# A change to a kernel

A Trainium2 kernel in raw Bass. Each change is traced through the code before it is run; then its result is given, and at the end why.

## The inputs

From the reference program:

~~~python
D_MODEL = 1024
BATCH = 1
SEQ = 1024
DEPTH = 2
GRID_W = 64
CTX_LEN = 256
EPS = 1e-6
NEG = -1e30
Q_BLOCK = 128
ROPE_DIM = 64
ROPE_THETA = 10000.0
A_HEADS = 8
A_KV_HEADS = 2
A_HEAD_DIM = ROPE_DIM
A_WINDOW = 128
B_HEADS = 4
B_HEAD_DIM = ROPE_DIM
C_HEADS = 4
C_Q_RANK = 256
C_KV_RANK = 128
C_NOPE_DIM = 128
C_ROPE_DIM = ROPE_DIM
C_V_DIM = 128
D_HEADS = 8
D_HEAD_DIM = 64
D_WIN_ROWS = 8
D_WIN_COLS = 16
MIX_EVEN = A_HEADS * A_HEAD_DIM + B_HEADS * 2 * B_HEAD_DIM
MIX_ODD = C_HEADS * C_V_DIM + D_HEADS * D_HEAD_DIM
EVEN_SPLITS = (A_HEADS * A_HEAD_DIM, A_KV_HEADS * A_HEAD_DIM, A_KV_HEADS * A_HEAD_DIM, B_HEADS * 2 * B_HEAD_DIM, B_HEADS * 2 * B_HEAD_DIM, B_HEADS * 2 * B_HEAD_DIM, MIX_EVEN)
ODD_SPLITS = (C_Q_RANK, C_KV_RANK, C_ROPE_DIM, D_HEADS * D_HEAD_DIM, D_HEADS * D_HEAD_DIM, D_HEADS * D_HEAD_DIM, MIX_ODD)
IN_EVEN = sum(EVEN_SPLITS)
IN_ODD = sum(ODD_SPLITS)
DEPTH_2 = 1
PLE_DIM = 256
HEAD_DIM = 64
ATTN_WIDTH = D_MODEL // 2
SSM_GROUP = 16
def setup_inputs(seed=0):
    out = dict(first_inputs(seed))
    for name, value in second_inputs(seed + 1).items():
        if name != "x":
            out[name + "_2"] = value
    return out
def setup_inputs(seed=0):
    import zlib
    import numpy as np
    out = dict(_drawn_inputs(seed))
    spreads = {}
    factors = {'ev_norm_g': 8.0,
     'ev_b_ada': 3.395,
     'ev_a_sink': 8.0,
     'ev_b_lambda': 8.0,
     'ev_b_subln_g': 8.0,
     'od_norm_g': 8.0,
     'od_b_ada': 4.978,
     'od_c_q_norm_g': 8.0,
     'od_c_kv_norm_g': 8.0,
     'od_d_rpb': 8.0,
     'final_norm_g': 3.056,
     'mix_norm_2': 8.0,
     'q_norm_2': 8.0,
     'k_norm_2': 8.0,
     'lambda_re_2': 64.0,
     'lambda_im_2': 55.016,
     'log_dt_2': 57.976,
     'b_re_2': 64.0,
     'b_im_2': 64.0,
     'c_re_2': 64.0,
     'c_im_2': 64.0,
     'b_glu_2': 40.836,
     'ple_norm_2': 64.0,
     'p_2': 2.893,
     'w_ple_gate_2': 4.329,
     'w_ple_proj_2': 2.895}
    for name, (base, spread) in spreads.items():
        noise = np.random.default_rng([zlib.crc32(name.encode()), seed]).standard_normal(out[name].shape)
        drawn = base * np.exp(spread * noise) if base else spread * noise
        out[name] = jnp.asarray(drawn.astype(out[name].dtype))
    for name, factor in factors.items():
        out[name] = (out[name] * factor).astype(out[name].dtype)
    return out
~~~

## The kernel

This version passes the check below. Parts that the changes do not touch are left out, as marked.

~~~python
import math
from contextlib import ExitStack
import numpy as np
import concourse.bass as bass
from concourse import mybir
F32 = mybir.dt.float32
ACT = mybir.ActivationFunctionType
ALU = mybir.AluOpType
AX_X = mybir.AxisListType.X
P = 128
D = 1024
KC = D // P
S = 1024
L = 256
NT = S // P
NTC = (S + L) // P
EPS = 1e-6
MASKED = -3e30
HD = 64
# ... lines 20 to 26 left out
def shape_constants():
# ... lines 28 to 31 left out
    ang = np.concatenate([ar, ar, ac, ac], -1).astype(np.float32)
    cos, sin = np.cos(ang).astype(np.float32), np.sin(ang).astype(np.float32)
    sign = np.where((np.arange(64) % 32) < 16, -1.0, 1.0).astype(np.float32)
    lay = lambda a: np.ascontiguousarray(a.reshape(NT, P, 64).transpose(1, 0, 2)).reshape(P, NT * 64)
# ... lines 36 to 42 stand in the diff
    first_row = np.clip(q_row - 4, 0, 8)
    key = np.arange(P)[None]
    row_ok = (key // 8 >= first_row) & (key // 8 < first_row + 8)
    x = 8 * (np.arange(384)[None] // P) + np.arange(384)[None] % 8
    col_ok = (x - 8 - q_col >= -8) & (x - 8 - q_col < 8)
    add = lambda ok: np.where(ok, 0.0, MASKED)
# ... lines 49 to 61 left out
class Ring:
    def __init__(self, tensor, banks, full, drained):
        self.tensor, self.banks, self.full, self.drained = tensor, banks, full, drained
        self.side, self.count, self.total = [], [], {side: 0 for side in drained}
# ... lines 66 to 70 left out
    def bank(self, f):
        return self.tensor[:, self.banks[f % len(self.banks)], :]
    def wait_free(self, eng, f):
        if f >= len(self.banks):
            self.wait_drained(eng, f - len(self.banks))
    def wait_full(self, eng, f):
        eng.wait_ge(self.full, f + 1)
    def wait_drained(self, eng, f):
        eng.wait_ge(self.drained[self.side[f]], self.count[f])
    def written(self, ins):
        ins.then_inc(self.full, 1)
    def consumed(self, ins, f):
        ins.then_inc(self.drained[self.side[f]], 1)
def build(nc, io, out):
    x, ctx_in = io["x"][0], io["ctx"][0]
    ctx = ExitStack()
    with ctx:
        def sb(name, n, dt=F32):
            return ctx.enter_context(nc.sbuf_tensor(name, [P, n], dt))
        def sem(name):
            return ctx.enter_context(nc.semaphore(name))
# ... lines 92 to 115 left out
        RP = sb("RP", 7168)
        RX = sb("RX", 3 * 1024)
# ... lines 118 to 123 left out
        RM = sb("RM", 1024)
# ... lines 125 to 127 left out
        hT3 = hT[:, :].rearrange("p (k t) -> p k t", k=KC)
# ... lines 129 to 134 left out
        psum = ctx.enter_context(nc.psum_tensor("psum", [P, 8, 512], F32))
# ... lines 136 to 139 left out
        main = Ring(psum, [0, 1, 2, 3, 4], sem("main_full"), {"act": sem("main_read_act"), "dve": sem("main_read_dve"), "context": sem("main_context_read")})
# ... lines 141 to 173 left out
        s_table = sem("bias_tables_step")
        s_tables = sem("bias_tables_ready")
# ... lines 176 to 181 stand in the diff
        s_rec = sem("pair_reciprocals_ready")
        s_gated = sem("columns_gated")
# ... lines 184 to 257 left out
        def new_weights(src, k, ncols, slot=None):
# ... lines 259 to 265 left out
        def kview(ap):
            return ap.rearrange("(k p) c -> p k c", p=P)
# ... lines 268 to 277 left out
        def plan_ada_chunk(a):
            j = len(a["w"]) + (0 if a["part"] == "cols" else 4)
            step = {"n": None, "fill": None, "turned": []}
            if len(a["w"]) < a["chunks"]:
                first = a["layer"] == 0 and a["part"] == "cols"
# ... lines 283 to 298 left out
        def plan_groups(tiles, gain, modulated, by_columns=False):
# ... lines 300 to 302 left out
                g = {"tiles": tiles[at:at + n], "first": xn_count[0] + at, "after": None, "gain": gain, "mod": modulated,
                     "j": 1 if tiles[at] >= NT else 0, "by_columns": by_columns, "fills": [None] * KC, "planned": 0, "side": None}
# ... lines 305 to 322 left out
            r = {"kind": "norm", "tiles": [{"t": t, "x": new_x(), "rq": new_rms(), "xn": xn_count[0] + i}
                                           for i, t in enumerate(tiles)], "groups": gs, "jobs": jobs}
# ... lines 325 to 329 left out
        def plan_proj(src, k, ncols, kind, tiles, dst, side="dve", turns=0, lhs=None, gain=None, y=None, turned_by=None,
                      back=False, hooks=None, jobs={}, needs={}, w=None, beside=None, beside_at={}, ahead=None, ahead_at=None):
            n = new_weights(src, k, ncols) if w is None else w
            r = {"kind": kind, "w": n, "dst": dst, "turns": turns, "lhs": lhs or "h", "gain": gain, "y": y, "tiles": [],
                 "back": back}
            for at, t in enumerate(tiles):
                j = {"t": t, "m": main.new(side), "hook": None, "jobs": jobs.get(at, []), "needs": needs.get(at)}
                if hooks and t in hooks:
                    j["hook"] = hooks[t]
                    number_hook(hooks[t])
                number_turns(j["jobs"])
                j["ahead"] = ahead if at == ahead_at else None
                if j["ahead"]:
                    for pc in ahead["pieces"]:
                        pc["rings"], pc["m"] = [main, main], [None, None]
                    if kind == "rope_part":
                        last_piece = ahead["pieces"][-1]
                        last_piece["rings"][1], last_piece["m"][1] = turn, turn.new("dve")
                if turns:
                    who = turned_by or "act"
                    if who == "both":
                        who = "act" if t % 2 else "dve"
                    j["f"] = turn.new(who)
                    j["st"] = new_stage(j["f"])
                if kind in ("latent_in", "qknorm"):
                    j["rq"] = new_rms()
                r["tiles"].append(j)
                weights[n]["last"] = j["m"]
                j["beside"] = []
                for t_b in beside_at.get(at, ()):
                    j["beside"].append({"t": t_b, "m": main.new("act")})
                    weights[beside["w"]]["last"] = j["beside"][-1]["m"]
                if j["ahead"]:
                    for pc in ahead["pieces"]:
                        for lane in range(2):
                            if pc["m"][lane] is None:
                                pc["m"][lane] = main.new("dve")
            r["beside"], r["ahead"], r["ahead_at"] = beside, ahead, ahead_at
            return r
        seven_slabs = [0]
        row_pairs = [0]
        def new_slab(n, pieces):
            seven_slabs[0] += 1
            return {"n": n, "w": w_buf(n), "pieces": pieces, "ready": 4 * seven_slabs[0]}
# ... lines 374 to 385 stand in the diff
                q[name] = main.new("act" if name == "p1" else "dve")
            if slab["n"] is not None:
                weights[slab["n"]]["last"] = q["p3"]
            return q
        def plan_crossed(srcs, dsts, columns, rows_at, first_at):
# ... lines 391 to 396 left out
            for i, n in enumerate(ws):
                for b in range(2):
                    block = [w_buf(n)[:, :, 256 * b + P * j:256 * b + P * j + P] for j in range(2)]
                    view = rows_at[2 * i + b].rearrange("p (i k t) -> p i k t", i=4, k=4)
# ... lines 401 to 408 left out
        def number_scores_ahead(u):
            for pc in u["pieces"]:
                pc["rings"] = [main, main]
                pc["m"] = [None, None]
# ... lines 413 to 424 stand in the diff
                if turns:
                    j["f"] = turn.new(turned_by or ("act" if j["t"] % 2 else "dve"))
                    j["st"] = new_stage(j["f"])
            if kind == "gate":
                first = len(y_free)
# ... lines 430 to 435 left out
                r["tiles"].append(j)
            for t in tiles[plain::2]:
# ... lines 438 to 440 left out
                if ahead and t == tiles[-2]:
                    for u in ahead:
# ... lines 443 to 449 stand in the diff
                number_turn(b)
                number_turn(a)
                r["seven"].append(q)
                r["tiles"] += [a, b]
            if kind == "gate":
                y_free[first:] = [(s_stage, j["st"] + 1) for j in r["tiles"]]
# ... lines 456 to 458 left out
        def plan_across(src, dst, columns, sums_at, first_at, y, inverse, context, back, ahead=()):
# ... lines 460 to 466 left out
            for b in range(2):
                block = [w_buf(n)[:, :, 256 * b + P * j:256 * b + P * j + P] for j in range(2)]
                at = 2048 * (row_pairs[0] % 2)
                view = sums_at[:, at:at + 2048].rearrange("p (i k t) -> p i k t", i=4, k=4)
# ... lines 471 to 495 left out
        def plan_direct(src, k, blocks, ntok, dst, rhs="h"):
# ... lines 497 to 502 left out
                    weights[n]["last"] = m
# ... lines 504 to 509 stand in the diff
                u["at"], u["g"] = at, pair_count[0]
                pair_count[0] += 1
                if u["first"]:
# ... lines 513 to 516 left out
                if kind not in ACROSS:
                    divided[0] += 1
# ... lines 519 to 524 stand in the diff
                    tiles = [x for x in tiles if x[0] == 0]
                cuts = list(range(len(tiles) % 4 if kind == "diff" else 0, len(tiles), 4))
# ... lines 527 to 530 left out
                if kind == "diff":
                    if tiles[8:]:
                        halves = [turn.new("act"), turn.new("act")]
                        u["turns"].append({"ring": turn, "c": chunk_count[0], "tiles": tiles[:8], "halves": halves, "f": halves[1],
                                           "end": chunk_count[0] + 2, "home": 0})
                        chunk_count[0] += 2
                    u["turns"].append({"ring": turn, "c": chunk_count[0], "tiles": tiles[-2:], "f": turn.new("act"),
                                       "end": chunk_count[0] + 2, "home": 1})
# ... lines 539 to 542 left out
                        u["turns"].append({"ring": ring, "tiles": tiles[at:at + w], "end": chunk_count[0] + 2,
                                           "home": RP[:, 5120 + P * at:5120 + P * (at + w)] if at < 16 else RS[:, 1536:2048]})
# ... lines 545 to 548 left out
                    ch = {"ring": turn, "c": chunk_count[0], "tiles": tiles[cuts[c]:cuts[c + 1]], "end": chunk_count[0] + 1}
# ... lines 550 to 631 left out
            r = {"kind": kind, "w": ws, "yT": yT, "src": src, "dst": dst, "tiles": [], "groups": gs, "gated_here": False,
                 "jobs": planned([(place, gs[g], n) for place, g, n in schedule]), "pairs_out": [],
                 "slabs": [new_slab(n, p) for n, p in zip(ws, pieces)]}
            for i, t in enumerate(tiles):
                r["tiles"].append({"t": t, "m": [None, None], "x": new_x(), "xn": xn_count[0] + i, "rq": None, "rq2": None, "at": i,
                                   "turned": None})
            def turn_later(i):
                r["tiles"][i]["turned"] = turn.new("act")
# ... lines 640 to 646 left out
                pair = {"at": p, "tiles": r["tiles"][2 * p:2 * p + 2], "quads": [None, None]}
                r["pairs_out"].append(pair)
                for name in ("rq", "rq2") if kind == "final" else ("rq",):
                    for j in pair["tiles"]:
# ... lines 651 to 656 left out
                        for i, j in enumerate(pair["tiles"]):
# ... lines 658 to 670 left out
        stages = []
        with_ctx, tokens = list(range(NTC)), list(range(NT))
# ... lines 673 to 691 left out
            r["tiles"] = [{"t": t, "m": main.new("dve"), "hook": None, "jobs": jobs.get(t, []), "now": now.get(t, []),
                           "needs": {4: gs[1], 8: gs[2]}.get(t)} for t in tiles]
            for j in r["tiles"]:
# ... lines 695 to 697 left out
                    r["tiles"][i]["f"] = turn.new("act")
                    r["tiles"][i]["st"] = new_stage(r["tiles"][i]["f"])
                if j["t"] >= 4:
                    number_turns(j["jobs"])
            weights[n]["last"] = r["tiles"][-1]["m"]
# ... lines 703 to 708 left out
        def full_pieces(k0, w):
            return [{"at": at, "k0": k0 + at, "w": min(512, w - at), "add": None} for at in range(0, w, 512)]
# ... lines 711 to 718 left out
            return local + [{"at": at, "k0": S, "w": L, "add": None}], tiles
        pairs = []
# ... lines 721 to 732 left out
        pairs = []
        for t in with_ctx:
            k0 = 0 if t < NT else S
            for h in range(4):
                pairs.append({"t": t, "hp": h, "first": h == 0, "last": h == 3, "pieces": short_first(k0, S + L - k0),
                              "key_tiles": list(range(k0 // P, NTC)),
# ... lines 739 to 747 left out
        at = lambda home, *cs: [home[:, c:c + 1024] for c in cs]
# ... lines 749 to 757 left out
            def at(p):
                v = hT3[:, :, S:S + L] if p == 1 else y[:, :, 256 * (p - 2):256 * (p - 1)]
                v = v.rearrange("p (k h) (q t) -> p h q k t", h=2, q=2)
                return [v[:, i // 2, i % 2] for i in range(4)]
# ... lines 762 to 780 left out
        pairs = []
# ... lines 782 to 784 left out
                              "key_tiles": list(range(NTC)),
# ... lines 786 to 811 left out
        pairs = []
        for hp in range(4):
# ... lines 814 to 822 left out
        at = lambda home, *cs: [home[:, c:c + 1024] for c in cs]
# ... lines 824 to 833 left out
        gs[1]["side"] = "act"
        turns_mix = planned([(2, gs[1], 4), (3, gs[1], 4)])
        w2 = io["w_in_2"][0]
# ... lines 837 to 864 stand in the diff
        for q in dilated_queries["seven"][:2]:
            q["rows"]["after"] = (q["rows"]["ready"] - 1) % 2
        att_dil = plan_pairs("dilated", pairs, HD ** -0.5)
# ... lines 868 to 884 left out
        for _ in range(4):
            ssm["send"].append((main.new("dve"), main.new("dve")))
            plan_gate()
        for _ in range(4):
# ... lines 889 to 894 left out
        for _ in range(4):
# ... lines 896 to 911 left out
        ple = {"kind": "ple", "w": [], "tiles": [], "pairs_ple": [], "slabs": [], "order": []}
# ... lines 913 to 917 left out
        ple["tiles"] = [{"t": t, "x": new_x(), "fg": [None, None], "fp": [None, None], "jobs": [[], []]} for t in tokens]
        for p in range(4):
            pair = {"at": p, "tiles": ple["tiles"][2 * p:2 * p + 2], "quads": [None, None]}
# ... lines 921 to 925 left out
                    for i, j in enumerate(pair["tiles"]):
# ... lines 927 to 934 left out
                        pair["tiles"][i]["fp"][c] = main.new("dve")
# ... lines 936 to 940 left out
        for i, st in enumerate(stages):
            if st["kind"] == "across":
                gated_until[next(s["kind"] for s in stages[i:] if s["kind"] in ("gated", "final"))] = st["gated"]
        block = ctx.enter_context(nc.Block())
# ... lines 945 to 949 left out
            if i < out_even["tiles"][0]["x"]:
# ... lines 951 to 970 left out
        def pair_slot(st, u, lane):
            kind = st["kind"]
            i = 2 * ((u["at"] + 1) % 2 if kind == "latent" else u["at"] % 3) + lane
            if kind in ("window", "grid"):
                return RP[:, 848 * i:848 * i + 848]
# ... lines 976 to 981 stand in the diff
            return RS[:, 1024 * (c % 2):1024 * (c % 2) + 512]
        pad_zero = RM[:, 384:756]
# ... lines 984 to 992 left out
                    for j in s["tiles"]:
# ... lines 994 to 1007 left out
        last_norm = all_stages[1]["tiles"][-1]["xn"]
        row_m = RM[:, 0:1024]
        bank_o = psum[:, 7, :]
        def pair_turned(c):
            return RP[:, 5120 + c % 4 * 512:5632 + c % 4 * 512]
# ... lines 1013 to 1021 left out
            v = RP[:, at:at + P * len(ch["tiles"])].rearrange("p (i q) -> p i q", q=P)
# ... lines 1023 to 1032 left out
        def inverse_rows(st):
            if st["kind"] == "window":
                return RQ[0:8 * NTC, 16208:16208 + P]
            return gate[0:8 * NT, 1088:1088 + P]
        def pair_block(st, b):
            if st["kind"] == "grid":
                return RQ[:, 14336 + 1024 * (b % 2):15360 + 1024 * (b % 2)]
            return YR[:, (b % 2) * 512:(b % 2 + 1) * 512]
        def normed_out(g, k, src):
            t0, n = g["tiles"][0] * P, len(g["tiles"]) * P
# ... lines 1043 to 1088 left out
        def _(sp):
# ... lines 1090 to 1114 left out
            for n, (i, c) in enumerate(ple["order"]):
                j = ple["tiles"][i]
                half = slice(512 * c, 512 * c + 512)
# ... lines 1118 to 1120 left out
                sp.wait_ge(s_final[r], 32 * len(range(r, len(ple["tiles"]), 4)))
        @block.gpsimd
        def _(gp):
# ... lines 1124 to 1137 left out
                    turn.wait_full(gp, out_mix["tiles"][i - 3]["turned"])
# ... lines 1139 to 1161 left out
            for si, st in enumerate(stages):
                k = st["kind"]
                if k == "norm":
                    for j in st["tiles"]:
# ... lines 1166 to 1174 left out
                    for i, name in enumerate(("c_re_2", "c_im_2")):
                        c4 = io[name][0].rearrange("(h r t) c n -> h t r c n", h=2, t=2)
                        for half in range(2):
                            for two in range(2):
                                gp.dma_start(c_ordered[i, half, :, :, two, :], c4[half, two]).then_inc(s_order, 16)
# ... lines 1180 to 1182 left out
                elif k == "ssm_prep":
                    turn.wait_drained(gp, prep["wt"][-1])
                    gp.dma_start(end_weights, RP[:, 0:4096]).then_inc(s_kept[0], 16)
                    gp.wait_ge(s_ca, 1)
                    gp.dma_start(out_weights[0], RQ[:, 8192:10496]).then_inc(s_kept[1], 16)
                    gp.dma_start(out_weights[1], RP[:, 4096:6400]).then_inc(s_kept[1], 16)
# ... lines 1189 to 1192 left out
                    for i in [q["rows"]["after"] for q in dilated_queries["seven"][:2]]:
                        gp.dma_start(rotations[:, 2048 * i:2048 * i + 2048], RP[:, 2048 * i:2048 * i + 2048]).then_inc(s_kept[3 + i], 16)
                elif k in PAIRS:
                    ps = st["pairs"]
                    if k == "grid":
                        gp.wait_ge(s_mod, 4)
# ... lines 1199 to 1204 stand in the diff
                            gp.dma_start(rpb_rows[8 * r:8 * r + 8, :].rearrange("p (h n) -> p h n", h=2), src).then_inc(s_raw, 16)
                    def table_step(ins):
# ... lines 1207 to 1209 left out
                    def build_tables(hp):
                        gp.wait_ge(s_raw, 256 * (hp + 1))
                        if hp >= 2:
                            main.wait_drained(gp, ps[8 * (hp - 2) + 7]["pieces"][-1]["m"][1])
                        gp.wait_ge(s_table, table_step(gp.tensor_scalar(rpb_rows, rpb_rows, HD ** 0.5, None, ALU.mult)))
# ... lines 1215 to 1225 left out
                    def sink_columns(u):
# ... lines 1227 to 1232 left out
                        gp.tensor_scalar(slots[:, 2 * (u["at"] % 3):2 * (u["at"] % 3) + 2, u["w"]],
                                         sink[:, 2 * u["hp"]:2 * u["hp"] + 2], 1.0, None, ALU.mult).then_inc(s_sink, 1)
                    if k == "grid":
# ... lines 1236 to 1238 left out
                        gp.dma_start(RM[:, 0:512], io["k_mask_grid"]).then_inc(s_mask, 16)
# ... lines 1240 to 1298 left out
                    for j in st["tiles"]:
# ... lines 1300 to 1324 left out
                    ts = st["tiles"]
# ... lines 1326 to 1340 left out
                elif k == "ssm":
# ... lines 1342 to 1391 left out
                    gp.dma_start(wglu, kview(io["w_glu_2"][0])).then_inc(s_wglu, 16)
# ... lines 1393 to 1400 left out
                    load_y_and_gate(out_mix["tiles"][0])
                    gp.dma_start(p_nat, io["p_2"][0, 0].rearrange("(t p) c -> p t c", p=P)).then_inc(s_p, 16)
                    store_gate(st["gates"][12])
                    for j in out_mix["tiles"][1:3]:
                        load_y_and_gate(j)
                    gp.dma_start(w_proj, kview(io["w_ple_proj_2"][0])).then_inc(s_pw, 16)
# ... lines 1407 to 1409 left out
                    ts = st["tiles"]
                    for i, j in enumerate(ts):
                        if i < 4:
                            gp.wait_ge(s_xn, out_mix["tiles"][4 + i]["xn"] + 1)
# ... lines 1414 to 1417 left out
        def _(pe):
            def lhs_of(kind, t, k):
                if kind == "h":
# ... lines 1421 to 1426 stand in the diff
                turn.wait_drained(pe, g["fills"][-2])
            def turn_groups(jobs):
                for g, k in jobs:
                    if k == 0:
                        pe.wait_ge(s_xn, g["first"] + len(g["tiles"]))
                    f = g["fills"][k]
                    turn.wait_free(pe, f)
                    for i in range(len(g["tiles"])):
# ... lines 1435 to 1439 left out
            copied = []
            unturned = None
            carried = []
            def settle(fills=pending):
                for ring, f in fills:
                    ring.wait_drained(pe, f)
                fills.clear()
            def turn_stage(st, j):
# ... lines 1448 to 1452 left out
                turn.written(last)
            def seven_products(p, spots):
                slab, rows = p["slab"], p["rows"]
# ... lines 1456 to 1465 stand in the diff
                spots(0)
                pe.wait_ge(s_weight_sums, slab["ready"])
                pe.wait_ge(s_row_sums, rows["ready"])
# ... lines 1469 to 1475 left out
            def turn_product(j):
# ... lines 1477 to 1479 left out
                for b in range(4):
# ... lines 1481 to 1486 stand in the diff
                        for lane in lanes:
                            (q, kk), f, ring = u["qk"][i][lane], pc["m"][lane], pc["rings"][lane]
# ... lines 1489 to 1528 left out
            def modulation(a, c):
# ... lines 1530 to 1542 left out
                if step["turned"]:
                    part = mod_part(c - 1)
# ... lines 1545 to 1593 left out
                for j in st["tiles"][:4]:
# ... lines 1595 to 1599 left out
                    for j in st["tiles"][:2]:
# ... lines 1601 to 1604 left out
                    for j in st["tiles"][2:4]:
# ... lines 1606 to 1636 left out
            for si, st in enumerate(stages):
# ... lines 1638 to 1838 left out
                elif k in PAIRS:
# ... lines 1840 to 1845 left out
                    def turn_chunk(u, ch):
# ... lines 1847 to 1849 left out
                            pe.wait_ge(s_pexp, 2 * u["g"] + 1 + max(x[0] for x in ch["tiles"]))
                        ring = ch["ring"]
# ... lines 1852 to 1861 stand in the diff
                            return
                        ring.wait_free(pe, ch["f"])
                        for i, (lane, at, _) in enumerate(ch["tiles"]):
# ... lines 1865 to 1871 stand in the diff
                        for ch in u["turns"][chunks]:
                            for f in ch.get("halves", [ch["f"]]):
                                ch["ring"].wait_drained(pe, f)
                            for i, (lane, at, kt) in enumerate(ch["tiles"]):
                                if k == "latent":
                                    p_t = ch["home"][:, i * P:(i + 1) * P]
                                elif k == "diff":
                                    p_t = turned_diff(u, ch)[:, i * P:(i + 1) * P]
                                else:
                                    p_t = pair_turned(ch["c"] + i // 4)[:, i % 4 * P:(i % 4 + 1) * P]
                                vc = u["vc"][lane]
                                first, final = at == 0, at == n_last * P
# ... lines 1884 to 1889 left out
                            last.then_inc(s_chunk, 2)
                    def turn_back(u):
                        pe.wait_ge(s_ot, u["g"] + 1)
# ... lines 1893 to 3072 left out
        def _(act):
# ... lines 3074 to 3107 left out
            def turned(st, j):
# ... lines 3109 to 3111 left out
                tok = slice(t * P, (t + 1) * P)
# ... lines 3113 to 3118 left out
                else:
# ... lines 3120 to 3122 left out
                    if st["lhs"] == "h8":
                        o = o[:, :, t:S:8]
# ... lines 3125 to 3130 stand in the diff
                        last = fn(o, src, ACT.Copy, scale=subg)
                    elif st["gain"] is not None:
                        last = fn(o, src, ACT.Copy, scale=qkg[:, st["gain"]:st["gain"] + 1])
# ... lines 3134 to 3202 left out
            for si, st in enumerate(stages):
# ... lines 3204 to 3238 left out
                elif k in ("gated", "final", "plain"):
# ... lines 3240 to 3252 left out
                    def out_rows(pair):
                        for name in ("rq", "rq2") if k == "final" else ("rq",):
                            for j in pair["tiles"]:
                                first = k == "final" and name == "rq"
# ... lines 3257 to 3378 left out
                elif k in PAIRS:
# ... lines 3380 to 3394 left out
                    def turned_chunks(u, chunks):
                        for ch in chunks:
# ... lines 3397 to 3405 left out
                            if k == "diff":
                                free = before_last(ps, u, ch)
                                if free is not None:
                                    act.wait_ge(s_chunk, free)
# ... lines 3410 to 3420 left out
                            if k == "latent":
                                f = ch["halves"][0]
                                ring.wait_full(act, f)
                                if u["at"]:
                                    act.wait_ge(s_chunk, ps[u["at"] - 1]["turns"][u["turns"].index(ch)]["end"])
# ... lines 3426 to 3431 left out
                            if ch["c"] >= 4:
                                act.wait_ge(s_chunk, ch["c"] - 3)
                            n = len(ch["tiles"]) * P
                            ring.consumed(fn(pair_turned(ch["c"])[:, 0:n], ring.bank(ch["f"])[:, 0:n], ACT.Copy), ch["f"])
                    def pair_outputs(u):
                        if k == "latent":
                            return
                        act.wait_ge(s_chunk, u["turns"][-1]["end"])
# ... lines 3440 to 3445 stand in the diff
                        if k == "diff":
                            n = 4 * u["t"] + u["hp"]
                            square = fn(temp[:, P * u["hp"]:P * u["hp"] + P], bank_o[:, 0:P], ACT.Square,
# ... lines 3449 to 3451 left out
                            fn(pair_block(st, u["block"])[:, u["y"]:u["y"] + P], bank_o[:, 0:P], ACT.Copy,
                               scale=recips[:, u["at"] % 3, 0:1]).then_inc(s_ot, 1)
# ... lines 3454 to 3456 left out
                        fn(pair_out(u["g"]), bank_o[:, 0:P], ACT.Copy).then_inc(s_ot, 1)
# ... lines 3458 to 3472 left out
                    if k in HALVES:
# ... lines 3474 to 3481 left out
                        pair_outputs(ps[-1])
                        if k in ACROSS:
# ... lines 3484 to 3490 stand in the diff
                        for nxt in ps[i + 1:i + 2]:
                            for lane in range(2):
# ... lines 3493 to 3554 left out
def kernel(**inputs):
# ... lines 3556 to 3559 left out
    for name, a in list(inputs.items()) + list(shape_constants().items()):
        a = np.ascontiguousarray(a)
        arrays[f"in_{name}"] = a
        io[name] = nc.dram_tensor(f"in_{name}", a.shape, mybir.dt.from_np(a.dtype), kind="ExternalInput").ap()
# ... lines 3564 to 3567 left out
~~~

## The check

Each version is built for the chip and then run in the instruction-level simulator with its race detector on. The run must end, and the outputs must be finite and agree with the reference within bounds. A version can fail by a data race, a semaphore race, a deadlock, NaN or inf, wrong values, a read of memory that it has not written, or a refusal by the build. The simulator fills memory that was never written with NaN and refuses most reads of bytes that still belong to an earlier tile. The race detector takes semaphore waits and drains, with what follows from them, as order. Queue order serves between TensorE's matmuls and transposes, except in the row-tile case below; on another engine it does not order a compute instruction's write after an earlier compute instruction's read, whatever the distance. It also counts as data races, when nothing orders them, two engines on one PSUM bank and 32-partition quadrant, reads included; two matmuls from different row tiles of one tiling mode into one bank and quadrant; and two Pool instructions in which different Q7 cores both read or both write the same 16 partitions, the cores being counted from each operand's start partition. A wait on an engine's compute instruction covers its earlier compute instructions. Most reads of SBUF or PSUM bytes last written under another tensor's name are refused, padding included.

## Change 1, to the kernel above

~~~diff
--- before.py
+++ after.py
@@ -36,7 +36,11 @@
     by_columns = lambda a: a.reshape(16, 8, 8, 64).transpose(1, 0, 2, 3).reshape(S, 64)
     p = np.arange(P)[:, None]
     window = np.where(np.abs(np.arange(384)[None] - P - p) <= 128, 0.0, MASKED)
-    delta = p - (np.arange(1024)[None] - 7 * P)
+    in_class, query_class, query_in_class = np.arange(P)[None] % 32, p // 32, p % 32
+    query = 4 * query_in_class + query_class
+    near = lambda tiles: P * tiles + query - (4 * in_class + np.arange(P)[None] // 32)
+    far = lambda tiles: P * tiles + 4 * (query_in_class - np.arange(32)[None])
+    delta = np.concatenate([far(n) for n in (7, 6, 5, 4, 3, 2)] + [near(n) for n in (1, 0, 2, 1, 0)], 1)
     mult = dilated_multiplicity(delta)
     dilated = np.where(mult > 0, np.log(np.maximum(mult, 1.0)) * HD ** 0.5, MASKED)
     q_row, q_col = p // 8, p % 8
@@ -176,6 +180,7 @@
         s_sink = sem("sink_columns_ready")
         s_pexp = sem("pair_probabilities_ready")
         s_chunk = sem("pair_values_chunk_summed")
+        s_far = [sem(f"far_values{i}_gathered") for i in range(2)]
         s_context_gate = sem("context_gate_silu_ready")
         s_context_sum = sem("context_gate_summed")
         s_ot = sem("pair_outputs_copied")
@@ -374,12 +379,12 @@
         def new_columns(w, pieces):
             seven_slabs[0] += 1
             return {"n": None, "w": w, "pieces": pieces, "ready": 4 * seven_slabs[0]}
-        def new_rows(src, a, b, view):
+        def new_rows(src, a, b, view, in_classes=False):
             row_pairs[0] += 1
             def at(t):
                 v = src[:, :, t * P:(t + 1) * P] if src is not None else t
                 return v if isinstance(v, tuple) else (v[:, 0:4, :], v[:, 4:8, :])
-            return {"a": at(a), "b": at(b), "ready": row_pairs[0], "view": view}
+            return {"a": at(a), "b": at(b), "ready": row_pairs[0], "view": view, "in_classes": in_classes}
         def new_quad(slab, rows):
             q = {"slab": slab, "rows": rows}
             for name in ("p1", "p2", "p6", "p7", "p5", "p4", "p3"):
@@ -413,12 +418,13 @@
                 for lane in (1, 0):
                     pc["m"][lane] = main.new("dve")
         def plan_seven(kind, src, tiles, dst, plain, pieces, sums_at, first_at, y=None, gain=None, back=False, turned_by=None, ahead=(),
-                       ahead_sums=None):
+                       ahead_sums=None, in_classes=False):
             n = new_weights(src, KC, 512)
             turns = 0 if kind == "copy" else 4
             side = "dve" if kind == "rope" else "act"
             r = {"kind": kind, "w": n, "dst": dst, "turns": turns, "lhs": "h", "gain": gain, "y": y, "tiles": [], "back": back,
-                 "plain": [], "seven": [], "slab": new_slab(n, pieces), "first_at": first_at, "ahead": ahead}
+                 "plain": [], "seven": [], "slab": new_slab(n, pieces), "first_at": first_at, "ahead": ahead,
+                 "in_classes": in_classes}
             def tile(t):
                 return {"t": t, "m": None, "hook": None, "jobs": [], "needs": None}
             def number_turn(j):
@@ -443,7 +449,7 @@
                         number_scores_ahead(u)
                     home = home if ahead_sums is None else ahead_sums
                 view = home.rearrange("p (i k t) -> p i k t", i=4, k=4)
-                q = new_quad(r["slab"], new_rows(hT3, t, t + 1, [view[:, i] for i in range(4)]))
+                q = new_quad(r["slab"], new_rows(hT3, t, t + 1, [view[:, i] for i in range(4)], in_classes and not turns))
                 q["a"], q["b"] = a, b
                 for j in (b, a) if kind == "qknorm" else ():
                     j["rq"] = new_rms()
@@ -504,6 +510,10 @@
             return r
         block_count = [0]
         pair_count, chunk_count = [0], [0]
+        def far_parts(n):
+            return [(0, n)] if n <= P else [(0, 96), (96, n - 96)]
+        def in_classes(v):
+            return v.rearrange("p (i c) -> p c i", c=4)
         def plan_pairs(kind, pairs, scale, asides=()):
             todo = list(asides)
             for at, u in enumerate(pairs):
@@ -519,6 +529,9 @@
                     u["divided"] = divided[0]
                 u["rq"] = new_rms() if kind == "diff" and at == len(pairs) - 1 else None
                 tiles = [(lane, P * j, kt) for j, kt in enumerate(u["key_tiles"]) for lane in range(2)]
+                if u.get("far"):
+                    tiles = [(lane, u["far"] + P * j, kt) for j, kt in enumerate(u["key_tiles"]) for lane in range(2)]
+                    tiles += [(lane, at, None) for at, _ in far_parts(u["far"]) for lane in range(2)]
                 if kind == "latent":
                     tiles.sort()
                 if kind == "diff":
@@ -837,28 +850,31 @@
         qT, kT, vl = q_view(4096, 4, 1024), q_view(8192, 4, 1024), q_view(12288, 8, 512)
         u_ssm = RQ[:, 0:4096].rearrange("p (g s c) -> p g s c", g=32, s=8)
         stages += [prep,
-                   plan_proj(kview(w2[:, 1024:1536]), KC, 512, "copy", tokens[:4], vl, side="act",
+                   plan_proj(kview(w2[:, 1024:1536]), KC, 512, "copy", tokens[:4], vl, side="act", lhs="hc",
                              jobs=turns_mix, needs={0: gs[0]}),
                    plan_proj(kview(w2[:, 2048:2560]), KC, 512, "ssm_in", tokens, u_ssm, side="act", lhs="h8",
                              hooks={1: "c", 2: "end", 5: "toeplitz"}, needs={0: gs[1]}),
                    ]
         stages[-2]["tiles"][2]["turned_behind"] = (1, 3, 5, 7)
         stages[-2]["tiles"][3]["turned_behind"] = (0, 2, 4, 6)
-        mask_dilated = RM[:, 0:1024]
+        mask_dilated = RM[:, 0:832]
+        far_values = [[RX[:, 512 * i:512 * i + 512] for i in range(4)],
+                      [RX[:, 2048:2560], RX[:, 2560:3072], RP[:, 3072:3584], RP[:, 3584:4096]]]
         pairs = []
         for t in tokens:
             for hp in range(4):
-                w, m0 = (t + 1) * P, (7 - t) * P
-                pieces = full_pieces(0, w)
-                for pc in pieces:
-                    pc["add"] = mask_dilated[:, m0 + pc["at"]:m0 + pc["at"] + pc["w"]]
-                pairs.append({"t": t, "hp": hp, "first": hp == 0, "last": hp == 3, "pieces": pieces,
-                              "key_tiles": list(range(t + 1)),
+                far = 32 * (t - 1) if t >= 3 else 0
+                key_tiles = [t - 1, t] if far else list(range(t + 1))
+                w = far + P * len(key_tiles)
+                end = 448 if far else 832
+                pieces = [{"at": 0, "k0": P * key_tiles[0], "w": w, "far": far, "add": mask_dilated[:, end - w:end]}]
+                pairs.append({"t": t, "hp": hp, "first": hp == 0, "last": hp == 3, "pieces": pieces, "far": far,
+                              "key_tiles": key_tiles,
                               "qk": [[(qT[64 * a:64 * a + 64, hp, t * P:(t + 1) * P], kT[64 * a:64 * a + 64, hp, :])
                                       for a in range(2)]],
                               "v": vl, "vc": [128 * hp, 128 * hp + 64], "y": 128 * hp, "to": y_dil[:, :, t * P:(t + 1) * P]})
         stages += [plan_seven(kind, kview(w2[:, c:c + 512]), ts, dst_j, 0, homes[j % 2], RP[:, 0:4096], YR[:, 0:256],
-                                   gain=gain, turned_by="act", ahead=pairs[:2] if kind == "copy" else ())
+                                   gain=gain, turned_by="act", ahead=pairs[:2] if kind == "copy" else (), in_classes=True)
                         for j, (kind, c, ts, dst_j, gain) in enumerate((("qknorm", 0, tokens, qT, 0), ("qknorm", 512, tokens, kT, 1),
                                                                         ("copy", 1024, tokens[4:], vl, None)))]
         dilated_queries = stages[-3]
@@ -976,6 +992,8 @@
             if kind == "dilated" and u["at"] < 2:
                 at = 4096 + 256 * u["at"] + 128 * lane
                 return RP[:, at:at + 128]
+            if kind == "dilated":
+                return RP[:, 448 * i:448 * i + 448]
             return RP[:, 1280 * i:1280 * i + 1280] if i < 4 else RX[:, 1280 * (i - 4):1280 * (i - 3)]
         bada_row = [RX[:, 2048:3072], RM[:, 0:1024]]
         def mod_part(c):
@@ -1199,6 +1217,14 @@
                     if k == "dilated":
                         gp.wait_ge(s_xn, out_odd["tiles"][-1]["xn"] + 1)
                         gp.dma_start(mask_dilated, io["k_mask_dilated"]).then_inc(s_mask, 16)
+                        values = stages[si - 1]["seven"]
+                        main.wait_full(gp, values[-1]["p3"])
+                        main.wait_drained(gp, values[0]["p3"])
+                        for i, tiles in enumerate(((0, 1, 2, 3), (3, 4, 5))):
+                            for at, t in enumerate(tiles):
+                                for c in range(4):
+                                    gp.dma_start(far_values[i][c][32 * at:32 * at + 32, :],
+                                                 vl[32 * c:32 * c + 32, t, :]).then_inc(s_far[i], 16)
                     def load_rpb(hp):
                         for r in range(16):
                             src = rpb_table[2 * hp:2 * hp + 2, :, 15 - r:31 - r, :].rearrange("h c i x -> c h (i x)")
@@ -1421,6 +1447,8 @@
                     return hT3[:, k, t * P:(t + 1) * P]
                 if kind == "h8":
                     return hT3[:, k, t:S:8]
+                if kind == "hc":
+                    return in_classes(hT3[:, k, t * P:(t + 1) * P])
                 return (cqT if kind == "cq" else ckvT)[:, k, t * P:(t + 1) * P]
             def wait_group(g):
                 turn.wait_drained(pe, g["fills"][-1])
@@ -1456,10 +1484,11 @@
                 w, a, b = slab["w"], rows["a"], rows["b"]
                 t1, t2, t3, t4 = weight_sums(slab)
                 s = rows["view"]
+                order = in_classes if rows["in_classes"] else lambda v: v
                 def product(f, lhs, rhs):
                     main.wait_free(pe, f)
                     for i in range(4):
-                        last = pe.matmul(main.bank(f)[:, 0:256], lhs(i), rhs[:, i, :], start=i == 0, stop=i == 3)
+                        last = pe.matmul(main.bank(f)[:, 0:256], order(lhs(i)), rhs[:, i, :], start=i == 0, stop=i == 3)
                     main.written(last)
                 product(p["p1"], lambda i: a[0][:, i, :], w[:, 0:4, 0:256])
                 product(p["p2"], lambda i: a[1][:, i, :], w[:, 4:8, 0:256])
@@ -1481,6 +1510,22 @@
                     last = pe.transpose(turn.bank(f)[:, b * P:(b + 1) * P], y_tile(j["at"])[:, P * b:P * b + P], ident[:, :])
                 turn.written(last)
             def unit_scores(u, pieces, lanes):
+                if u.get("far"):
+                    pc, = pieces
+                    far, n = pc["far"], u["t"] - 1
+                    for lane in lanes:
+                        (q, kk), f = u["qk"][0][lane], pc["m"][lane]
+                        main.wait_free(pe, f)
+                        pe.matmul(main.bank(f)[:, far:pc["w"]], q, kk[:, P * n:P * n + 2 * P], start=True, stop=True)
+                    for c in range(4):
+                        for lane in lanes:
+                            (q, kk), f = u["qk"][0][lane], pc["m"][lane]
+                            o = main.bank(f)[32 * c:32 * c + 32, 0:far].rearrange("p (j i) -> p j i", i=32)
+                            keys = kk[:, 0:P * n].rearrange("p (j c i) -> p c j i", c=4, i=32)[:, c]
+                            last = pe.matmul(o, q[:, 32 * c:32 * c + 32], keys, start=True, stop=True)
+                            if c == 3:
+                                main.written(last)
+                    return
                 for i in range(len(u["qk"])):
                     for pc in pieces:
                         keys = slice(pc["k0"], pc["k0"] + pc["w"])
@@ -1852,10 +1897,11 @@
                         if "halves" in ch:
                             for f in ch["halves"]:
                                 ring.wait_free(pe, f)
-                            for i, (lane, at, _) in enumerate(ch["tiles"]):
+                            for i, (lane, at, kt) in enumerate(ch["tiles"]):
+                                n = dict(far_parts(u["far"]))[at] if kt is None else P
                                 for half, f in enumerate(ch["halves"]):
                                     rows = slice(HD * half, HD * half + HD)
-                                    last = pe.transpose(ring.bank(f)[:, HD * i:HD * i + HD], pair_slot(st, u, lane)[rows, at:at + P],
+                                    last = pe.transpose(ring.bank(f)[0:n, HD * i:HD * i + HD], pair_slot(st, u, lane)[rows, at:at + n],
                                                         ident[rows, rows])
                                     if i == len(ch["tiles"]) - 1:
                                         ring.written(last)
@@ -1865,7 +1911,38 @@
                             last = pe.transpose(ring.bank(ch["f"])[:, i * P:(i + 1) * P],
                                                 pair_slot(st, u, lane)[:, at:at + P], ident[:, :])
                         ring.written(last)
+                    def values_with_far(u):
+                        settle(copied)
+                        pe.wait_ge(s_ot, u["g"])
+                        ch, = u["turns"]
+                        for f in ch["halves"]:
+                            ch["ring"].wait_drained(pe, f)
+                        pe.wait_ge(s_far[0], 16 * 16)
+                        if u["far"] > P:
+                            pe.wait_ge(s_far[1], 16 * 12)
+                        parts = far_parts(u["far"])
+                        for i, (lane, at, kt) in enumerate(ch["tiles"]):
+                            p_t = pair_turned(ch["c"] + i // 4)[:, i % 4 * P:(i % 4 + 1) * P]
+                            vc, o = u["vc"][lane], bank_o[64 * lane:64 * lane + 64, 0:P]
+                            if kt is not None:
+                                last = pe.matmul(o, u["v"][:, kt, vc:vc + 64], p_t, start=kt == u["key_tiles"][0], stop=False)
+                                continue
+                            if lane:
+                                continue
+                            part = [x[0] for x in parts].index(at)
+                            n = parts[part][1]
+                            for c in range(4):
+                                for half in range(2):
+                                    p_h = pair_turned(ch["c"] + (i + half) // 4)[:, (i + half) % 4 * P:((i + half) % 4 + 1) * P]
+                                    vc = u["vc"][half]
+                                    last = pe.matmul(bank_o[64 * half:64 * half + 64, 32 * c:32 * c + 32],
+                                                     far_values[part][c][0:n, vc:vc + 64], p_h[0:n, 32 * c:32 * c + 32],
+                                                     start=False, stop=part == len(parts) - 1)
+                        last.then_inc(s_chunk, 2)
                     def pair_values(u, chunks):
+                        if u.get("far"):
+                            values_with_far(u)
+                            return
                         settle(copied)
                         pe.wait_ge(s_ot, u["g"])
                         n_last = len(u["key_tiles"]) - 1
@@ -3125,6 +3202,9 @@
                     elif st["back"]:
                         o = o.rearrange("p k (r b c) -> p k b r c", r=16, b=8)[:, :, t]
                         src = src.rearrange("p b (r c) -> p b r c", r=16)
+                    elif st.get("in_classes"):
+                        o = o[:, :, tok].rearrange("p b (c i) -> p b i c", c=4)
+                        src = src.rearrange("p b (i c) -> p b i c", c=4)
                     else:
                         o = o[:, :, tok]
                     if st["gain"] == "subln":
@@ -3440,6 +3520,10 @@
                         if k == "diff" or k in ACROSS:
                             if u["first"] and u["block"] >= 2:
                                 act.wait_ge(s_ystore[u["block"] % 2], 16 * (u["block"] // 2))
+                        if k == "dilated":
+                            o = in_classes(pair_block(st, u["block"])[:, u["y"]:u["y"] + P])
+                            fn(o, bank_o[:, 0:P].rearrange("p (c i) -> p c i", c=4), ACT.Copy).then_inc(s_ot, 1)
+                            return
                         if k in ACROSS:
                             fn(pair_block(st, u["block"])[:, u["y"]:u["y"] + P], bank_o[:, 0:P], ACT.Copy).then_inc(s_ot, 1)
                             return
@@ -3484,7 +3568,10 @@
                             f = st["inverses"]
                             n = sums_of(st).shape[1]
                             main.wait_full(act, f)
-                            main.consumed(fn(inverse_rows(st), main.bank(f)[0:n, 0:P], ACT.Copy), f)
+                            o, src = inverse_rows(st), main.bank(f)[0:n, 0:P]
+                            if k == "dilated":
+                                o, src = in_classes(o), src.rearrange("p (c i) -> p c i", c=4)
+                            main.consumed(fn(o, src, ACT.Copy), f)
                         continue
                     for i, u in enumerate(ps):
                         turned_chunks(u, [u["turns"][c] for c in (0, 2, 1)])
~~~

### Trace

1. The hunks, in order.
- `delta` becomes 6·32 + 2·128 + 3·128 = 832 columns.
- `s_far[0..1]` are new semaphores.
- `new_rows` and `plan_seven` carry a class flag.
- `far_parts` and `in_classes` are helpers, and `plan_pairs` builds new tile lists.
- The stage list gains `lhs="hc"`, mask `RM[:, 0:832]`, `far_values` in RX 0:3072 and RP 3072:4096, and one piece per pair.
- `pair_slot` for dilated is RP `448*i`.
- Pool gathers with 16 + 12 DMAs.
- PE gets `lhs_of`, `order`, far scores, partial transposes and `values_with_far`.
- ACT gets a class-ordered turn, a reordered output and reordered inverses.

2. Token order. `turned` writes `o` at 32c+i from `src` at 4i+c, so qT and kT hold each tile by class. The mask's query is `4 * query_in_class + query_class` with p = 32c+i, the same map, and `near` uses the same map for keys. Value tiles 0..3 use `lhs="hc"`, where stationary column 32c+i is token 4i+c. Tiles 4..7 use `order(lhs(i))` with the flag true because `turns` is 0 for copy. Both kinds of value rows therefore match the keys.

3. Mask slices. At t=0, w=128 and columns 704:832 are `near(0)`. At t=2, w=384 and 448:832 are `near` 2,1,0. At t=3, far=64, w=320 and 128:448 are far(3), far(2), near(1), near(0); key tiles 0, 1, 2, 3 lie at distances 3, 2, 1, 0. At t=7, far=192, w=448 and 0:448 begins at far(7). All agree. Dropping cross-class keys from distance 2 on needs their multiplicity to be zero. Those deltas are at least 129; the body of `dilated_multiplicity` is left out.

4. Scores. At t=7, n=6. The near matmul fills columns 192:448 with keys 768:1024. Class c then writes partitions 32c..32c+31, columns 0:192, from a key view [64, 6, 32]. The width of 448 fits a 512-column bank. Does the second `start=True` destroy the near result? The Trainium skill's PSUM page says that the flag clears bits, not data, and nothing accumulates into this bank afterwards, so the near scores survive. Lane 0 and lane 1 use different row tiles but also different banks, `pc["m"][0]` and `pc["m"][1]`. `written` fires at c == 3 in lane order, once per lane.

5. Probability slots. Six slots of 448 end at RP 2688; the first two pairs use RP 4096:4608; turned data begins at 5120. The far values at 3072:4096 meet none of them. Does pair 2, now writing RP 1792:2688, overrun row sums still being read? Its score fills follow the last quad's p3 on PE. The engine that waits for those fills has the product matmuls complete, because matmuls finish in program order. That overlap is ordered.

6. Tile list. At t=7 the tiles are (0,192), (1,192), (0,320), (1,320), then far (0,0), (1,0), (0,96), (1,96): eight, filling two halves of 64·8 = 512 columns. At t=3 there are six tiles. `ch, = u["turns"]` needs one chunk with `halves`. The line cutting these chunks is left out, though the old `pair_turned(ch["c"] + i // 4)` shows chunks wider than four. `then_inc(s_chunk, 2)` equals what the old path adds per chunk of two halves.

7. Partial transposes. With n=64 or 96 the output is `bank(f)[0:n, ...]`. Are the rows above n read uninitialised? The ACT copy may take them, but the turn banks were filled by earlier full uses under the same tensor name. `p_h[0:n, ...]` then excludes them, so they reach no product.

8. Value sums. Near matmuls start lane 0 in quadrants 0-1 and lane 1 in quadrants 2-3, so neither clears the other's bits. The second near tile and all far products use `start=False` onto columns whose bits the first near matmul set. For part 0 at t=7, n=96 covers tiles 0,1,2 in `far_values[0]` rows 0..95; part 1 covers 3,4,5 in `far_values[1]` rows 0..95. At t=5 the single part of 128 covers tiles 0..3. At t=6 part 1 is 64 rows, tiles 3 and 4. Lane 1 uses tile i+1, which is its neighbour in the list. Every operand starts at partition 0, so the shorter K=64 does not give two row tiles of one mode.

9. Semaphores of the gather. `s_far[0]` gets 4·4 DMAs, 256 in all, and PE waits 256. `s_far[1]` gets 3·4, 192, and PE waits 192 when far > 128, t = 6 and 7. Each wait is for the complete total, so shared increments cannot satisfy it early.

10. Sources of the gather. Tiles 0..3 were written by ACT copies from main banks. Gpsimd waits `main.wait_full` on the last p3, and PE passed the drains of much earlier fills before issuing it, so those copies are covered. Tiles 4 and 5 belong to quad 0, whose p3 is the last product numbered and is drained by DVE. The combination lines are left out; if p3's consumer writes last, the wait covers both tiles.

11. Destinations. RP 3072:4096 held row sums, read by PE products no later than the last p3, so `wait_full` closes that. RX 0:2560 was already slot space in this stage. The extra 2560:3072 is the end of the third x tile, whose first 512 columns were already overlapped. The old first RX writer came after pair 2's scores; the gather comes slightly sooner. Does an x store still read RX? The s_xn wait covers normalisation, but store waits are left out. Nothing printed shows a late RX reader, and five projection stages separate them. Later x loads into RX already had to wait for the old slots.

12. Deadlock. Gpsimd issues the mask DMA before its new waits. Of gpsimd's work in this stage, the scores ahead, numbered before the last quad, need only that mask; the last p3 therefore does not need anything printed later on gpsimd. Whether `values_with_far` is called only once per pair, since it ignores `chunks`, rests on left-out callers; with one chunk a single call is consistent.

13. Output. ACT writes position 4i+c from bank column 32c+i, undoing the order, and the inverses use the same map along their 128 query columns. Gating therefore multiplies matching tokens. The patterns have at most three free dimensions, as the `back` branch has.

14. Weighing. No printed line yields a fault. The riskiest access is the gather into RX/RP reading vl tiles 4 and 5, closed by the two main-ring waits; the remaining doubt is in left-out consumers and RX stores. The forecast is a pass, with a data race as the chief alternative.

Verdict before the run: it passes the check (chance of passing: 68 in 100).

### Result

The version was refused by the build.

~~~text
AssertionError: matmul: the stationary operand (lhsT) lowers to [[10240, 128], [1, 4], [4, 32]], which must be a [K, M] pattern with exactly one free dimension (got 3 dims including the partition dim); slice or rearrange lhsT so its free dims merge (the compiler back end: "RHS AP can only have one free dimension")
  line 3652, in kernel: build(nc, io, out)
  line 1443, in build: @block.tensor
  line 1817, in _: last = pe.matmul(main.bank(f)[:, c0:c0 + nc_], lhs_of(st["lhs"], j["t"], kk), w,
~~~

## Why change 1 failed

Another version passed the same check. Against the failing version (the hunks that bear on the fault; one other is left out):

~~~diff
--- before.py
+++ after.py
@@ -36,9 +36,9 @@
     by_columns = lambda a: a.reshape(16, 8, 8, 64).transpose(1, 0, 2, 3).reshape(S, 64)
     p = np.arange(P)[:, None]
     window = np.where(np.abs(np.arange(384)[None] - P - p) <= 128, 0.0, MASKED)
-    in_class, query_class, query_in_class = np.arange(P)[None] % 32, p // 32, p % 32
+    query_class, query_in_class = p // 32, p % 32
     query = 4 * query_in_class + query_class
-    near = lambda tiles: P * tiles + query - (4 * in_class + np.arange(P)[None] // 32)
+    near = lambda tiles: P * tiles + query - np.arange(P)[None]
     far = lambda tiles: P * tiles + 4 * (query_in_class - np.arange(32)[None])
     delta = np.concatenate([far(n) for n in (7, 6, 5, 4, 3, 2)] + [near(n) for n in (1, 0, 2, 1, 0)], 1)
     mult = dilated_multiplicity(delta)
@@ -379,12 +379,12 @@
         def new_columns(w, pieces):
             seven_slabs[0] += 1
             return {"n": None, "w": w, "pieces": pieces, "ready": 4 * seven_slabs[0]}
-        def new_rows(src, a, b, view, in_classes=False):
+        def new_rows(src, a, b, view):
             row_pairs[0] += 1
             def at(t):
                 v = src[:, :, t * P:(t + 1) * P] if src is not None else t
                 return v if isinstance(v, tuple) else (v[:, 0:4, :], v[:, 4:8, :])
-            return {"a": at(a), "b": at(b), "ready": row_pairs[0], "view": view, "in_classes": in_classes}
+            return {"a": at(a), "b": at(b), "ready": row_pairs[0], "view": view}
         def new_quad(slab, rows):
             q = {"slab": slab, "rows": rows}
             for name in ("p1", "p2", "p6", "p7", "p5", "p4", "p3"):
@@ -449,7 +449,7 @@
                         number_scores_ahead(u)
                     home = home if ahead_sums is None else ahead_sums
                 view = home.rearrange("p (i k t) -> p i k t", i=4, k=4)
-                q = new_quad(r["slab"], new_rows(hT3, t, t + 1, [view[:, i] for i in range(4)], in_classes and not turns))
+                q = new_quad(r["slab"], new_rows(hT3, t, t + 1, [view[:, i] for i in range(4)]))
                 q["a"], q["b"] = a, b
                 for j in (b, a) if kind == "qknorm" else ():
                     j["rq"] = new_rms()
@@ -850,7 +850,7 @@
         qT, kT, vl = q_view(4096, 4, 1024), q_view(8192, 4, 1024), q_view(12288, 8, 512)
         u_ssm = RQ[:, 0:4096].rearrange("p (g s c) -> p g s c", g=32, s=8)
         stages += [prep,
-                   plan_proj(kview(w2[:, 1024:1536]), KC, 512, "copy", tokens[:4], vl, side="act", lhs="hc",
+                   plan_proj(kview(w2[:, 1024:1536]), KC, 512, "copy", tokens[:4], vl, side="act",
                              jobs=turns_mix, needs={0: gs[0]}),
                    plan_proj(kview(w2[:, 2048:2560]), KC, 512, "ssm_in", tokens, u_ssm, side="act", lhs="h8",
                              hooks={1: "c", 2: "end", 5: "toeplitz"}, needs={0: gs[1]}),
@@ -874,7 +874,8 @@
                                       for a in range(2)]],
                               "v": vl, "vc": [128 * hp, 128 * hp + 64], "y": 128 * hp, "to": y_dil[:, :, t * P:(t + 1) * P]})
         stages += [plan_seven(kind, kview(w2[:, c:c + 512]), ts, dst_j, 0, homes[j % 2], RP[:, 0:4096], YR[:, 0:256],
-                                   gain=gain, turned_by="act", ahead=pairs[:2] if kind == "copy" else (), in_classes=True)
+                                   gain=gain, turned_by="act", ahead=pairs[:2] if kind == "copy" else (),
+                                   in_classes=dst_j is qT)
                         for j, (kind, c, ts, dst_j, gain) in enumerate((("qknorm", 0, tokens, qT, 0), ("qknorm", 512, tokens, kT, 1),
                                                                         ("copy", 1024, tokens[4:], vl, None)))]
         dilated_queries = stages[-3]
@@ -1224,7 +1225,7 @@
                             for at, t in enumerate(tiles):
                                 for c in range(4):
                                     gp.dma_start(far_values[i][c][32 * at:32 * at + 32, :],
-                                                 vl[32 * c:32 * c + 32, t, :]).then_inc(s_far[i], 16)
+                                                 vl[c:P:4, t, :]).then_inc(s_far[i], 16)
                     def load_rpb(hp):
                         for r in range(16):
                             src = rpb_table[2 * hp:2 * hp + 2, :, 15 - r:31 - r, :].rearrange("h c i x -> c h (i x)")
@@ -1447,8 +1448,6 @@
                     return hT3[:, k, t * P:(t + 1) * P]
                 if kind == "h8":
                     return hT3[:, k, t:S:8]
-                if kind == "hc":
-                    return in_classes(hT3[:, k, t * P:(t + 1) * P])
                 return (cqT if kind == "cq" else ckvT)[:, k, t * P:(t + 1) * P]
             def wait_group(g):
                 turn.wait_drained(pe, g["fills"][-1])
@@ -1484,11 +1483,10 @@
                 w, a, b = slab["w"], rows["a"], rows["b"]
                 t1, t2, t3, t4 = weight_sums(slab)
                 s = rows["view"]
-                order = in_classes if rows["in_classes"] else lambda v: v
                 def product(f, lhs, rhs):
                     main.wait_free(pe, f)
                     for i in range(4):
-                        last = pe.matmul(main.bank(f)[:, 0:256], order(lhs(i)), rhs[:, i, :], start=i == 0, stop=i == 3)
+                        last = pe.matmul(main.bank(f)[:, 0:256], lhs(i), rhs[:, i, :], start=i == 0, stop=i == 3)
                     main.written(last)
                 product(p["p1"], lambda i: a[0][:, i, :], w[:, 0:4, 0:256])
                 product(p["p2"], lambda i: a[1][:, i, :], w[:, 4:8, 0:256])
@@ -1521,7 +1519,7 @@
                         for lane in lanes:
                             (q, kk), f = u["qk"][0][lane], pc["m"][lane]
                             o = main.bank(f)[32 * c:32 * c + 32, 0:far].rearrange("p (j i) -> p j i", i=32)
-                            keys = kk[:, 0:P * n].rearrange("p (j c i) -> p c j i", c=4, i=32)[:, c]
+                            keys = kk[:, 0:P * n].rearrange("p (j i c) -> p c j i", c=4, i=32)[:, c]
                             last = pe.matmul(o, q[:, 32 * c:32 * c + 32], keys, start=True, stop=True)
                             if c == 3:
                                 main.written(last)
~~~

The message itself gives the rule: a stationary operand must be a [K, M] pattern with exactly one free dimension. None of the skill pages gives this limit.

The plain projection of `vl` was changed to `lhs="hc"`, and `lhs_of` then returned `in_classes(hT3[:, k, t * P:(t + 1) * P])`. The helper is `v.rearrange("p (i c) -> p c i", c=4)`. It turns 128 unit-step columns into class `c` with step 1 and count 4, followed by `i` with step 4 and count 32. That is the printed `[[10240, 128], [1, 4], [4, 32]]`. The next class starts 1 element on, while a run of 32 spans 4·32 = 128, so the two free dimensions cannot merge. The first such matmul stops the build.

`order(lhs(i))` in `seven_products` builds the same kind of operand for tiles 4 to 7. It would likely be refused next (not run).

The repair removes `hc`, `order` and the `new_rows` flag, so values keep token order. `in_classes=dst_j is qT` leaves only the queries permuted. The classes are then picked by `vl[c:P:4, t, :]` in the gather and by the `"p (j i c) -> p c j i"` view of the moving operand `keys`; `near` drops its key permutation to match. This cures the cause, because no stationary operand is read through a permuted view any more; the queries are permuted when ACT writes them into `qT`, and PE reads them there with step 1.

On a chip. The build refuses this version, so no program exists and nothing reaches a chip.

The trace in hindsight. Step 2 went wrong. It read `lhs="hc"` as "stationary column 32c+i is token 4i+c" and `order(lhs(i))` as the same map. Both readings are right about values, but the step never wrote out the steps and counts of the pattern or asked whether LDWEIGHTS accepts it. Writing `"p (i c) -> p c i"` as [1, 4], [4, 32] shows two free dimensions. The neighbouring `h8` operand, `hT3[:, k, t:S:8]`, is strided as well, but with one step only, which is what keeps it legal in the passing kernel.

Step 13 counted dimensions only for ACT operands and carried nothing back to TensorE.

Step 8 holds on row tiles. It says K=64 gives no two row tiles of one mode because every operand starts at partition 0; near sums use 128 rows and far sums 64, 96 or 128, but with one start partition there is one row tile, whatever the tile modes. The passing version keeps these row counts. Step 7's claim that earlier full fills cover the unwritten rows was only asserted, with no fill traced.

To carry over. When a change permutes a matmul's stationary operand through a rearranged view, write its pattern as [step, count] pairs and check that the free dimensions merge into one. A single stride such as `t:S:8` does, whereas a split-and-swap such as `"p (i c) -> p c i"` does not.
